# A change to a kernel

A Trainium2 kernel in raw Bass. Each change is traced through the code before it is run; then its result is given, and at the end why.

## The inputs

From the reference program:

~~~python
D_MODEL = 2048
BATCH = 1
SEQ = 256
DEPTH = 1
DEC_BATCH = 8
DEC_SEQ = 8
PAST_LEN = 2048
PAGE_SIZE = 128
NORM_EPS = 1e-6
RWKV_HEAD_DIM = 64
RWKV_WIDTH = D_MODEL // 2
RWKV_HEADS = RWKV_WIDTH // RWKV_HEAD_DIM
W_LORA = 96
A_LORA = 96
G_LORA = 256
RWKV_PROJ = 3 * RWKV_WIDTH + W_LORA + A_LORA + G_LORA
RWKV_GN_EPS = 64e-5
V_DIM = 128
MLA_WIDTH = D_MODEL - RWKV_WIDTH
MLA_HEADS = MLA_WIDTH // V_DIM
Q_LORA = 512
KV_LORA = 256
NOPE_DIM = 128
ROPE_DIM = 64
ROPE_THETA = 10000.0
MLA_SCALE = (NOPE_DIM + ROPE_DIM) ** -0.5
Q_BLOCK = 128
IN_PROJ = RWKV_PROJ + Q_LORA + KV_LORA + ROPE_DIM
MIX_WIDTH = RWKV_WIDTH + MLA_WIDTH
MEM_TOKENS = 256
MEM_HEADS = 4
MEM_HEAD_DIM = 128
MEM_WIDTH = MEM_HEADS * MEM_HEAD_DIM
MEM_SCALE = MEM_HEAD_DIM ** -0.5
N_GROUPS = 4
EXPERTS_PER_GROUP = 8
N_EXPERTS = N_GROUPS * EXPERTS_PER_GROUP
TOP_K = 2
EXPERT_FF = 512
MOE_BLOCK = 128
kernel_name = "hymba_rwkv7_mla_hmoe_step"
F32 = jnp.float32
~~~

The reference program's inputs, by name, type and shape:

~~~text
x_prompt: float32 [1, 256, 2048]
x_sample: float32 [8, 8, 2048]
mem_prompt: float32 [1, 256, 2048]
cache_kv_latent: float32 [1, 160, 128, 256]
cache_k_rope: float32 [1, 160, 128, 64]
cache_mem_k: float32 [1, 8, 256, 4, 128]
cache_mem_v: float32 [1, 8, 256, 4, 128]
state_rwkv: float32 [1, 8, 16, 64, 64]
state_rwkv_shift: float32 [1, 8, 3520]
page_table: int32 [8, 16]
ln_mix_g: float32 [1, 2048]
w_in: float32 [1, 2048, 4352]
rwkv_mu: float32 [1, 3520]
rwkv_w0: float32 [1, 1024]
rwkv_w_w2: float32 [1, 96, 1024]
rwkv_a0: float32 [1, 1024]
rwkv_w_a2: float32 [1, 96, 1024]
rwkv_w_g2: float32 [1, 256, 1024]
rwkv_k_k: float32 [1, 1024]
rwkv_k_a: float32 [1, 1024]
rwkv_r_k: float32 [1, 16, 64]
rwkv_gn_g: float32 [1, 1024]
rwkv_gn_b: float32 [1, 1024]
mla_q_norm_g: float32 [1, 512]
mla_w_qb: float32 [1, 512, 1536]
mla_kv_norm_g: float32 [1, 256]
mla_w_kvb: float32 [1, 256, 2048]
w_out: float32 [1, 2048, 2048]
ln_mem_g: float32 [1, 2048]
mem_norm_g: float32 [1, 2048]
w_mq: float32 [1, 2048, 512]
w_mk: float32 [1, 2048, 512]
w_mv: float32 [1, 2048, 512]
w_mo: float32 [1, 512, 2048]
ln_moe_g: float32 [1, 2048]
w_router_c: float32 [1, 2048, 4]
b_router_c: float32 [1, 4]
w_router_f: float32 [1, 2048, 32]
b_router_f: float32 [1, 32]
w_gate: float32 [1, 32, 2048, 512]
w_up: float32 [1, 32, 2048, 512]
w_down: float32 [1, 32, 512, 2048]
final_norm_g: float32 [2048]
~~~

## The kernel

This version passes the check below. Parts that the changes do not touch are left out, as marked.

~~~python
import math
from contextlib import ExitStack
import concourse.bass as bass
import numpy as np
from concourse import mybir
F32 = mybir.dt.float32
I32 = mybir.dt.int32
ALU = mybir.AluOpType
ACT = mybir.ActivationFunctionType
AX = mybir.AxisListType
D = 2048
DT = D // 128
SEQ, NB, ND = 256, 8, 8
TILE = (128, 128, NB * ND)
T = sum(TILE)
# ... lines 16 to 31 left out
CH = 32
SUB = 16
NCH = SEQ // CH
HP = 8
# ... lines 36 to 56 left out
        at, n = TABLE_AT[name]
# ... lines 58 to 107 left out
        at, n = VECTOR_AT[name]
        return self.vectors[:, at:at + n]
    def table(self, name):
        at, n = TABLE_AT[name]
        return self.tables_sb[:, at:at + n]
def load_front(nc, d, S):
    with ExitStack() as ctx:
# ... lines 115 to 120 left out
        cleared = sem("cleared"); rows_in = sem("vec_in"); x_in = [sem(f"x_in{i}") for i in range(3)]; prev_in = sem("prev_in"); tables_in = sem("tables_in"); ident_in = sem("ident_in")
# ... lines 122 to 127 left out
        at = [128 * i for i in range(3)]
        hT, xT = S.mix, S.xT
        squares = [S.xh[:, :, :].rearrange("p t n -> p (t n)")[:, D * e:D * e + D] for e in (0, 1, 0)]
        with nc.Block() as block:
# ... lines 132 to 184 left out
            def _(act):
# ... lines 186 to 191 left out
                for name, n in VECTORS[1:]:
                    r = VECTOR_AT[name][0]
                    src = d['rwkv_r_k'][0].rearrange("h n -> (h n)") if name == 'r_k' else d[names[name]][0]
# ... lines 195 to 223 left out
            def _(dve):
                def scale(i):
# ... lines 226 to 254 left out
                src = p_v[:, 0:224].rearrange("p (t b) -> p t b", b=8)
# ... lines 256 to 266 left out
def project_in(nc, d, S, outs):
    total = len(IN_TILES)
    MIXED = [s for s, (t, _, _) in enumerate(IN_TILES) if t < 28]
    with ExitStack() as ctx:
# ... lines 271 to 279 left out
        PAIR = 3 * T + E_W
        part = lambda i, n: lora[:, 2 * PAIR + T * i:2 * PAIR + T * i + n]
        cum, einv, bb = ([lora[:, PAIR * e + T * i:PAIR * e + T * i + T] for e in range(2)] for i in range(3))
# ... lines 283 to 290 left out
        high, low, done = sem("high"), sem("low"), sem("done"); parked = sem("xT_parked"); lora_in = sem("lora_in")
# ... lines 292 to 295 left out
        dst = [S.r[:, t, :] for t in range(8)] + [S.k[:, t, :] for t in range(8)] + [S.v[:, t, :] for t in range(8)] + [xw[:, 1, :], xa[:, :], xw[:, 2, :], xw[:, 3, :]] \
# ... lines 297 to 302 left out
        with nc.Block() as block:
# ... lines 304 to 455 left out
            def _(dve):
# ... lines 457 to 467 left out
                def front(j):
# ... lines 469 to 473 left out
                    dve.tensor_tensor_scan(cum[e], S.table("carry"), S.lw[:, j, :], 0.0, ALU.mult, ALU.add).then_inc(cum_made, 1)
                    dve.wait_ge(kp_part, j + 1)
                    dve.tensor_tensor(S.kp[:, j, :], S.kp[:, j, :], S.k[:, j, :], ALU.mult).then_inc(kp_made, 1)
# ... lines 477 to 479 left out
                    dve.scalar_tensor_tensor(nrm, S.r[:, j, :], r_k[:, j:j + 1], S.kp[:, j, :], ALU.mult, ALU.mult).then_inc(nrm_made, 1)
# ... lines 481 to 506 left out
                for s, (t, c, m) in enumerate(IN_TILES):
# ... lines 508 to 518 left out
                    elif t % 2:
                        dve.wait_ge(done, s + 1)
                        dve.wait_ge(other, t - 28)
                        dve.tensor_copy(dst[t], bank[0:m, 0:T]).then_inc(other, 1)
# ... lines 523 to 525 left out
                        finish_front(starts[s - 3])
FULL = HP * T
CHAIN = [(1, 0), (2, 3), (4, 5), (6, 7)] + [(0, 0)] * 5
FIN_ROUND = 4
# ... lines 530 to 545 stand in the diff
        if c == FIN_ROUND:
            uses += [(("fin", 0), "A"), (("fin", 1), "A")]
        if c >= FIN_ROUND and c < HP:
            uses.append((("cen", c - FIN_ROUND), "VA"))
# ... lines 550 to 570 left out
def rwkv_heads(nc, d, S, outs, sb):
    with ExitStack() as ctx:
# ... lines 573 to 576 left out
        at = {n: sum(w for _, w in names[:i]) for i, (n, _) in enumerate(names)}
        S.arena = sb("rw_arena", [128, sum(w for _, w in names)])
        S.at_X, S.at_solve = at["X"], at["solve"]
        eall = S.eall
        def flat(n, off, w):
            return S.arena[:, at[n] + off:at[n] + off + w]
# ... lines 583 to 585 left out
        rho, be, ka, al, bend = r, a, S.kp, S.al, lw
        pairs = lambda x: x.rearrange("p (m h n) -> p m h n", h=2, n=64)
        Ak = pairs(flat("epos", 0, 2048)); lower = flat("st_in", 0, 2048).rearrange("p (u z s) -> p u z s", z=2, s=CH); D_ = flat("tmp", 1536, 1024).rearrange("p (s u) -> p s u", s=CH)
        AkS = flat("epos", 2048, 256).rearrange("p (j n) -> p j n", j=HP)
        alflat = S.al.rearrange("p t n -> p (t n)"); aflat = S.a.rearrange("p t n -> p (t n)"); vflat = S.v.rearrange("p t n -> p (t n)"); lwflat = S.lw.rearrange("p t n -> p (t n)"); kpflat = S.kp[:, :, :].rearrange("p j t -> p (j t)")
        TN = alflat[:, 0:2048].rearrange("p (u z c) -> p u z c", z=4, c=SUB); TNS = alflat[:, 2048:2304].rearrange("p (j n) -> p j n", j=HP)
        W = {"be": flat("X", 0, 4096), "ke": S.arena[:, at["bb"]:at["bb"] + 4096]}
        WS = {"be": flat("X", 4096, 768).rearrange("p (j n) -> p j n", j=HP), "ke": kpflat[:, 0:768].rearrange("p (j n) -> p j n", j=HP)}
        units = {f: x.rearrange("p (m h n) -> p m h n", h=2, n=128) for f, x in W.items()}
        sides = {f: x.rearrange("p (m h z t) -> p m h z t", h=2, z=4, t=CH)[:, :, :, 0:4:3, :] for f, x in W.items()}
# ... lines 596 to 598 left out
        b_exp = vflat[:, 0:HP * 288].rearrange("p (j b n) -> p j b n", j=HP, b=4); k_exp = lwflat[:, 0:HP * 288].rearrange("p (j b n) -> p j b n", j=HP, b=4)
        Dl = flat("solve", 0, 3168).rearrange("p (b x) -> p b x", b=6)[:, :, 0:16 * CH].rearrange("p b (t s) -> p b t s", s=CH); tri = flat("solve", 0, CH * CH).rearrange("p (t s) -> p s t", t=CH)
        Tm = flat("solve", 3168, 1536).rearrange("p (b c s) -> p b c s", b=6, c=SUB); prod = flat("extra", 0, 512)
        DSm = flat("tmp", 2560, 256).rearrange("p (j s b) -> p j s b", j=HP, s=8); DSc = flat("tmp", 2816, 256).rearrange("p (s m) -> p s m", s=8)
# ... lines 603 to 614 stand in the diff
        st_out = [S.st_out, flat("einv", 0, 512)]
        bank = [ctx.enter_context(nc.psum_tensor(f"hb{i}", [128, 512], F32)) for i in range(8)]
        USES = head_uses()
        AT = {n: i for i, (n, _) in enumerate(USES)}
        count = lambda e, i: sum(e in x for _, x in USES[:i + 1])
        B = lambda n: bank[AT[n] % 8]
        filled = sem("rw_filled"); emptied = {"V": sem("rw_emptied_v"), "A": sem("rw_emptied_a")}
        names = ["bend_made", "kend_made", "cleared", "DS_summed", "laid", "multiplied", "solved", "turned_back", "lower_made", "tns_made", "spread_made", "Rk_masked", "exp_made", "R_exp_made", "mt_eye", "mts_eye", "g2_in", "biased", "g_maxed", "g_inverted", "scaled", "fin_out"]
        (bend_made, kend_made, cleared, DS_summed, laid, multiplied, solved, turned_back, lower_made, tns_made, spread_made, Rk_masked, exp_made, R_exp_made, mt_eye, mts_eye, g2_in, biased, g_maxed, g_inverted, scaled, fin_out) = (sem("rw_" + n) for n in names)
# ... lines 624 to 629 left out
        cut = lambda x, p: x.rearrange("p (j t) -> p j t", j=2 if p < 4 else HP)
# ... lines 631 to 635 left out
        def front_ends(eng, q):
            e = eall[:, 4 * q:4 * q + 4, :, :]
            for dst, src, made in ((bend, be, bend_made), (kend, ka, kend_made)):
                eng.tensor_tensor(pv(dst, q), pv(src, q), e[:, :, 0, :].unsqueeze(3).to_broadcast([128, 4, NCH, CH]), ALU.mult)
                eng.tensor_tensor(sv(dst, q), sv(src, q), e[:, :, 1, :].unsqueeze(3).to_broadcast([128, 4, NB, ND]), ALU.mult).then_inc(made, 1)
        full_of = lambda eng, n: eng.wait_ge(filled, AT[n] + 1)
        empty_of = lambda eng, e, n: eng.wait_ge(emptied[e], count(e, AT[n]))
        with nc.Block() as block:
            @block.sync
            def _(sp):
                def load(p):
                    for jj in range(2):
                        for h in range(2):
                            sp.dma_start(st_in[p][64 * jj:64 * jj + 64, :, 64 * h:64 * h + 64], state[:, 4 * p + 2 * jj + h, :, :].rearrange("b v k -> v b k")).then_inc(st_loaded[p], 16)
                full_of(sp, ("off", 1))
                load(0)
# ... lines 652 to 657 stand in the diff
                for j in range(HP):
                    sp.wait_ge(emptied["A"], count("A", AT[("st", j, 1)]))
                    for h in range(2):
                        sp.dma_start(state_out[:, 2 * j + h, :, :].rearrange("b v k -> v b k"), st_out[j % 2][64 * h:64 * h + 64, :].rearrange("v (b k) -> v b k", b=NB)).then_inc(st_stored[j % 2], 16)
# ... lines 662 to 667 left out
            def _(pool):
                pool.memset(DSc, 0.0).then_inc(cleared, 1)
                pool.memset(flat("solve", 3168, 1440), 0.0).then_inc(cleared, 1)
                pool.wait_ge(cleared, 2)
# ... lines 672 to 682 stand in the diff
                        empty_of(pool, "A", ("Rk", q, h))
# ... lines 684 to 697 stand in the diff
                    js = slice(4 * u, 4 * u + 4)
                    pool.tensor_tensor(mts[:, js, :, 0:64], eye.to_broadcast([128, 4, NB, 64]), eall[:, js, 1, :].unsqueeze(3).to_broadcast([128, 4, NB, 64]), ALU.mult).then_inc(mts_eye, 1)
# ... lines 700 to 707 stand in the diff
                empty_of(pool, "V", ("KS", 1))
                sample_R("ke", k_exp)
            @block.tensor
            def _(pe):
                def both(m, q, lhs, rhs):
                    for h in range(2):
                        free(pe, (m, q, h))
                    for jj in range(4):
                        j = 4 * q + jj
                        for i in range(2):
                            for x, h in ((0, 0), (1, 1), (1, 0), (0, 1)):
                                hk, t = slice(64 * h, 64 * h + 64), slice(128 * i + 64 * x, 128 * i + 64 * x + 64)
                                ins = pe.matmul(B((m, q, h))[64 * x:64 * x + 64, 128 * jj + 64 * i:128 * jj + 64 * i + 64], lhs[hk, j, t], rhs[hk, j, t], start=True, stop=True)
                                if jj == 3 and i == 1 and (x, h) in ((1, 0), (0, 1)):
                                    ins.then_inc(filled, 1)
                def sample(n, lhs, rhs):
                    free(pe, n)
                    for j in range(HP):
                        for x in range(2):
                            for h in range(2):
                                hk, t = slice(64 * h, 64 * h + 64), slice(SEQ + 32 * x, SEQ + 32 * x + 32)
                                ins = pe.matmul(B(n)[64 * h + 32 * x:64 * h + 32 * x + 32, 32 * j:32 * j + 32], lhs[hk, j, t], rhs[hk, j, t], start=True, stop=True)
                    ins.then_inc(filled, 1)
                def turn(f, n, x):
# ... lines 732 to 734 left out
                            ins = pe.transpose(B((f, n))[:, 128 * m:128 * m + 128], x[:, 2 * n + m // 2, 128 * (m % 2):128 * (m % 2) + 128], ident)
                    else:
                        for j in range(HP):
                            for h in range(2):
# ... lines 739 to 754 stand in the diff
                        pe.wait_ge(bend_made, 2)
                    if n[0] in pair and n[1] == "S":
                        sample(n, *pair[n[0]])
                    elif n[0] in pair and n[2] == 0:
                        both(n[0], n[1], *pair[n[0]])
# ... lines 760 to 766 stand in the diff
                        for h in range(2):
                            for x in range(2):
                                xx, o = slice(64 * x, 64 * x + 64), 16 * (2 * (m - 8 * u) + h)
                                ins = pe.matmul(B(("off", u))[xx, o:o + 16], lower[xx, 2 * m + h, :, :].rearrange("p z s -> p (z s)"), Bt[xx, 2 * m + h, :], start=True, stop=True)
                    ins.then_inc(filled, 1)
# ... lines 772 to 775 left out
                for u in range(2):
# ... lines 777 to 783 left out
                    ins.then_inc(filled, 1)
                Zs = units["be"]
                def by_pairs(n, j, lhs):
                    free(pe, (n, j))
                    for i in range(2):
                        for h in range(2):
                            for x in range(2):
                                xx, o = slice(64 * x, 64 * x + 64), 128 * (2 * i + h)
                                ins = pe.matmul(B((n, j))[xx, o:o + 128], lhs(xx, 2 * j + i, h), Zs[xx, 2 * j + i, h, :], start=True, stop=True)
                    ins.then_inc(filled, 1)
                def by_samples(n, u, lhs):
                    free(pe, (n, u))
                    for jj in range(4):
                        for g in range(4):
                            gg = slice(32 * g, 32 * g + 32)
                            ins = pe.matmul(B((n, u))[gg, 96 * jj:96 * jj + 96], lhs[gg, 4 * u + jj, :], WS["be"][gg, 4 * u + jj, :], start=True, stop=True)
                    ins.then_inc(filled, 1)
# ... lines 801 to 803 left out
                for j in range(HP):
                    empty_of(pe, "V", ("join", j // 4))
                    by_pairs("Z", j, lambda p, m, h: TN[p, 2 * m + h, :, :].rearrange("p z c -> p (z c)"))
# ... lines 807 to 820 stand in the diff
                        for jj in range(4):
                            m = 2 * (4 * q + jj) + i
                            for h in range(2):
                                for g in range(4):
                                    gg, lo = slice(32 * g, 32 * g + 32), 32 * (g % 2)
# ... lines 826 to 831 stand in the diff
                        free(pe, ("N", q, g))
                    for jj in range(4):
                        for i in range(2):
                            m = 2 * (4 * q + jj) + i
                            o = 128 * jj + 64 * i
                            for h in range(2):
                                for g in range(4):
                                    gg = slice(32 * g, 32 * g + 32)
                                    ins = pe.matmul(B(("N", q, g))[64 * h:64 * h + 64, o:o + 64], units["ke"][gg, m, h, 32:96], rows["v"][gg, m, 64 * h:64 * h + 64], start=True, stop=True)
                                    if (jj, i, h) == (3, 1, 1):
                                        ins.then_inc(filled, 1)
                for q in range(2):
                    for x in range(2):
                        free(pe, ("Yl", q, x))
                    for jj in range(4):
                        for i in range(2):
                            m = 2 * (4 * q + jj) + i
                            o = 128 * jj + 64 * i
                            for x, h in ((1, 1), (0, 0), (0, 1), (1, 0)):
                                hk, xx = slice(64 * h, 64 * h + 64), slice(64 * x, 64 * x + 64)
                                ins = pe.matmul(B(("Yl", q, x))[hk, o:o + 64].rearrange("p (z t) -> p z t", z=2), rows["v"][xx, m, 64 * h:64 * h + 64], sides["ke"][xx, m, h, :, :], start=True, stop=True)
                                if (jj, i) == (3, 1) and x != h:
                                    ins.then_inc(filled, 1)
                def maps(j):
# ... lines 856 to 860 left out
                    ins.then_inc(filled, 1)
                    for n in range(2):
                        free(pe, ("mts", j, n))
                    for n in range(2):
# ... lines 865 to 867 left out
                        ins.then_inc(filled, 1)
                def states(j):
# ... lines 870 to 872 left out
                    if j == 0:
                        pe.wait_ge(exp_made, 8)
                        pe.wait_ge(R_exp_made, 2)
                    for n in range(2):
                        for h in range(2):
                            gg, hk = slice(64 * h + 32 * n, 64 * h + 32 * n + 32), slice(64 * h, 64 * h + 64)
                            pe.matmul(B(("st", j, n))[hk, 0:288], rowsS["v"][gg, j, :], k_exp[gg, j, :, :].rearrange("p b n -> p (b n)"), start=True, stop=False)
                    for n in range(2):
                        empty_of(pe, "V", ("mts", j, n))
                        for b in range(4):
                            for h in range(2):
                                hk = slice(64 * h, 64 * h + 64)
                                ins = pe.matmul(B(("st", j, n))[hk, 72 * b:72 * b + 72], sig0[j % 2][hk, 64 * (4 * n + b):64 * (4 * n + b) + 64], mts[hk, j, 4 * n + b, :], start=False, stop=(b == 3))
                        ins.then_inc(filled, 1)
                pe.wait_ge(exp_made, 4)
                pe.wait_ge(R_exp_made, 1)
                def chain(c):
                    free(pe, ("ch", c))
                    empty_of(pe, "V", ("ch", c - 1) if c >= 2 else ("MR", 1, 1, 3))
                    if c == 1:
                        empty_of(pe, "A", ("N", 1, 3))
# ... lines 894 to 900 stand in the diff
                    if c == 1:
                        empty_of(pe, "A", ("Yl", 1, 1))
                    for j in range(HP):
                        for h in range(2):
                            hk = slice(64 * h, 64 * h + 64)
                            ins = pe.matmul(B(("yp", c))[hk, CH * j:CH * j + CH], S.nn[hk, c - 1, j, :], rho[hk, j, CH * c:CH * c + CH], start=True, stop=True)
                    ins.then_inc(filled, 1)
                sg = S.sg
                gate_w = lambda t, j: w_g2[:, t, 128 * j:128 * j + 128]
                def gates(j):
# ... lines 911 to 914 left out
                    ins.then_inc(filled, 1)
                def finals():
                    empty_of(pe, "V", ("ch", NCH - 1))
                    for u in range(2):
# ... lines 919 to 921 left out
                        ins.then_inc(filled, 1)
                def centre(p):
# ... lines 924 to 928 left out
                    pe.matmul(B(("cen", p))[:, :], S.table("centre"), piece(y, p), start=True, stop=True).then_inc(filled, 1)
                def spread(p):
# ... lines 931 to 934 left out
                    ins.then_inc(filled, 1)
                def inverses(p):
# ... lines 937 to 941 left out
                    ins.then_inc(filled, 1)
# ... lines 943 to 973 left out
            def _(act):
                done = lambda ins: ins.then_inc(emptied["A"], 1)
                def plain(n):
# ... lines 977 to 983 stand in the diff
                        done(act.copy(tok[n[0]][:, 512 * n[1]:512 * n[1] + 512], src))
                    elif n[1] < 4:
                        done(act.copy(units[n[0]][:, 4 * n[1]:4 * n[1] + 4, :, 32:96], src.rearrange("p (m h n) -> p m h n", h=2, n=64)))
                    else:
                        done(act.copy(WS[n[0]][:, :, 0:64], src.rearrange("p (j n) -> p j n", n=64)))
# ... lines 989 to 995 stand in the diff
                for z in range(4):
                    act.activation(TN[:, :, z, :], Nt, ACT.Copy, scale=quarter[:, z:z + 1]).then_inc(spread_made, 1)
                for n in range(5):
                    plain(("ke", n))
# ... lines 1000 to 1021 left out
                def state(j):
                    if j >= 2:
                        act.wait_ge(st_stored[j % 2], 32 * (j // 2))
                    for n in range(2):
                        full_of(act, ("st", j, n))
                        src = B(("st", j, n))[:, 0:288].rearrange("p (b n) -> p b n", b=4)
# ... lines 1028 to 1035 left out
                act.wait_ge(cleared, 5)
                for c in range(HP + 1):
# ... lines 1038 to 1051 left out
                    if c == 1:
                        act.wait_ge(exp_made, 8)
                        act.wait_ge(R_exp_made, 2)
# ... lines 1055 to 1061 left out
                roots(4)
            @block.vector
            def _(dve):
                done = lambda ins: ins.then_inc(emptied["V"], 1)
# ... lines 1066 to 1093 stand in the diff
                    k_[0] += 1
                    dve.tensor_tensor(tmp, known, coefficients, ALU.mult).then_inc(multiplied, 1)
                    dve.wait_ge(multiplied, k_[0])
                    return dve.tensor_reduce(dst, tmp, AX.X, ALU.add)
                for t in range(1, SUB):
                    n, w = (6, 8) if t < 8 else (2, SUB)
                    part = prod[:, 0:n * w * w].rearrange("p (b c s) -> p b c s", b=n, c=w)[:, :, 0:t, 0:t]
                    solve(t, Tm[:, 0:n, 0:t, t], Dl[:, 0:n, t, 0:t].unsqueeze(2).to_broadcast([128, n, t, t]), Tm[:, 0:n, 0:t, 0:t], part).then_inc(solved, 1)
                    if t >= 2 and pending:
                        evict(pending.pop(0))
                    dve.wait_ge(solved, t)
                for n in pending:
# ... lines 1106 to 1112 stand in the diff
                spread_off(0)
                dve.transpose(Ts, Tm[:, 2:6, 0:8, 0:8].rearrange("p b c t -> p c b t")).then_inc(turned_back, 1)
                spread_off(1)
                dve.wait_ge(turned_back, 3)
                dve.tensor_tensor(TNS.rearrange("p j (b t) -> p j b t", b=4), Ts[:, :, 0:HP].rearrange("p c j -> p j c").unsqueeze(2).to_broadcast([128, HP, 4, 8]),
                                  S.table("own4").unsqueeze(1).unsqueeze(3).to_broadcast([128, HP, 4, 8]), ALU.mult).then_inc(tns_made, 1)
# ... lines 1119 to 1123 left out
                        ins = dve.scalar_tensor_tensor(o, B(("join", u))[:, 0:256].rearrange("p (u c) -> p u c", c=SUB), quarter[:, z + 1:z + 2], o, ALU.mult, ALU.add)
                    done(ins)
                for j in range(1, HP, 2):
                    full_of(dve, ("Z", j))
# ... lines 1128 to 1133 stand in the diff
                    full_of(dve, ("K", j))
                    o = W["ke"][:, 512 * j:512 * j + 512]
                    done(dve.tensor_tensor(o, o, B(("K", j))[:, :], ALU.add))
                for u in range(2):
# ... lines 1138 to 1154 stand in the diff
                    done(dve.tensor_tensor(o, o, B(("ch", c))[:, :], ALU.add))
                def output(c):
                    full_of(dve, ("yp", c))
                    o = y[:, :, CH * c:CH * c + CH]
# ... lines 1159 to 1165 left out
                def normalise(p):
# ... lines 1167 to 1171 left out
                    js = (2 * p, 2 * p + 1) if p < 4 else range(HP)
# ... lines 1173 to 1177 left out
                    dve.wait_ge(scaled, 2 * p + len(js))
# ... lines 1179 to 1205 left out
def mla_project(nc, d, S, outs):
    with ExitStack() as ctx:
# ... lines 1208 to 1230 left out
        at = {output: k for k, output in enumerate(outputs)}
        with nc.Block() as block:
            @block.sync
            def _(sp):
# ... lines 1235 to 1239 left out
                for i, n in enumerate(TILE):
                    sp.wait_ge(tok_copied, 2 * (i + 1))
                    for o, src in ((0, S.c_tok), (1, S.kp_tok)):
                        dst = outs[2 + o][0, 0, 128 * i:128 * i + 128, :] if i < 2 else outs[8 + o][0].rearrange("b t n -> (b t) n")
# ... lines 1244 to 1401 left out
def mla_prompt(nc, d, S):
    with ExitStack() as ctx:
# ... lines 1404 to 1412 left out
        with nc.Block() as block:
# ... lines 1414 to 1460 left out
            def _(dve):
# ... lines 1462 to 1466 left out
                def largest(g):
                    i, w = GROUPS[g][0], 128 * (GROUPS[g][0] + 1)
                    dve.wait_ge(scored, g + 1)
                    src = p_s[g % 2][:, :].rearrange("p (x n) -> p x n", x=4)
# ... lines 1471 to 1520 left out
    S.pages = sb("page_numbers", [1, NB * NPG], I32)
    S.lat = [sb(f"lat{i}", [128, NPG, KVL]) for i in range(NBUF)]; S.rope = [sb(f"rope{i}", [128, NPG, ROPE]) for i in range(NBUF)]
    S.table_in = S.semaphore(nc, "page_table_in"); S.sp_in = [S.semaphore(nc, f"pages_in_sp{i}") for i in range(NBUF)]; S.pool_in = [S.semaphore(nc, f"pages_in_pool{i}") for i in range(NBUF)]
# ... lines 1524 to 1527 left out
        for cache, dst, which in loads:
# ... lines 1529 to 2047 left out
        S.wmo_in = [sem(f"wmo_in{i}") for i in range(4)]
# ... lines 2049 to 2204 left out
    before = sum(n for _, _, n in S.still_parts[g][:k])
    at, first, n = S.still_parts[g][k]
    sp.dma_start(at[:, FF * first:FF * first + FF * n], w_granule(d, 4 + g % 2, STILLS[g // 2])[:, FF * before:FF * before + FF * n]).then_inc(S.still_in[g], 16)
def still_tile(S, g, t):
    for at, first, n in S.still_parts[g]:
# ... lines 2210 to 2212 left out
def memory_out_and_route(nc, d, S):
    T = S.T
    with ExitStack() as ctx:
# ... lines 2216 to 2219 left out
        w_router, bias, xT, ident = S.w_router, S.router_bias, S.xT, S.ident
# ... lines 2221 to 2235 left out
        before = S.tables_sb[:, TABLE_W - 128:TABLE_W]
# ... lines 2237 to 2246 left out
        with nc.Block() as block:
# ... lines 2248 to 2353 left out
            def _(dve):
# ... lines 2355 to 2369 left out
                uses = {6: 0, 7: 1, 8: 2, 10: 3, 11: 4, 12: 5, 14: 6, 15: 7}
# ... lines 2371 to 2442 left out
def experts(nc, d, S, ident):
    with ExitStack() as ctx:
# ... lines 2445 to 2462 left out
        halves = S.x2_dram.rearrange("t (h n) -> (t h) n", h=2)
# ... lines 2464 to 2698 left out
def combine(nc, d, S, outs):
    with ExitStack() as ctx:
# ... lines 2701 to 2705 left out
        with nc.Block() as block:
            @block.sync
            def _(sp):
                for i, n in enumerate(TILE):
# ... lines 2710 to 2712 left out
                    dst = outs[0][0, 128 * i:128 * i + 128, :] if i < 2 else outs[1].rearrange("b t n -> (b t) n")
                    sp.dma_start(dst, y[i][0:n, :]).then_inc(stored, 16)
                sp.wait_ge(stored, 48)
            @block.scalar
            def _(act):
                act.activation(ss[:, 0, 3:4], S.eps[:, :], ACT.Sqrt).then_inc(squared, 1)
                for i, n in enumerate(TILE):
# ... lines 2720 to 2723 left out
                    act.activation(ss[0:n, i, 1:2], ss[0:n, i, 0:1], ACT.Sqrt, bias=S.eps[0:n, :], scale=1.0 / D).then_inc(root, 1)
# ... lines 2725 to 2727 left out
                act.activation(y[2][0:n, D // 2:], gained[0:n, :], ACT.Copy, scale=ss[0:n, 2, 2:3]).then_inc(ready[1], 1)
# ... lines 2729 to 2740 left out
def build(nc, d, outs):
    with ExitStack() as ctx:
        sb = lambda n, s, t=F32: ctx.enter_context(nc.sbuf_tensor(n, s, t))
        sem = lambda n: ctx.enter_context(nc.semaphore(n))
        S = Shared()
        S.T = T
        S.x2_dram = nc.dram_tensor("x2_dram", [T, D], F32).ap()
        S.xT_dram = nc.dram_tensor("xT_dram", [128, DT * T], F32).ap()
        S.tables_sb = sb("tables_sb", [128, TABLE_W]); S.vectors = sb("vectors", [128, 256]); S.eps = sb("eps", [128, 1])
        S.ident = S.table("ident")
        S.slot_of = sb("slot_of", [128, 2 * SL]); S.no_row = sb("no_row", [128, 1]); S.row_base = sb("row_base", [128, 1]); S.row_of = sb("row_of", [128, 3, NE, 4])
        S.pos_of = sb("pos_of", [128, 3, NE + 1]); S.most = sb("most", [128, 1], I32); S.shift = sb("shift", [128, 1])
        S.shifted = sem("shifted"); S.w_in = [sem(f"w_in_e{g}") for g in range(6)]
        low = sb("low", [128, 3 * D]); S.low_row = low
        at = [0]
# ... lines 2756 to 2761 left out
        S.qa, S.kv, S.kr, S.k, S.sg, S.st_out = part(128, 4, T), part(128, 2, T), part(64, T), part(128, 8, T), part(128, 2, T), part(128, 512)
        at[0] = 0
        S.mem_kT, S.mem_v, S.mem_q = part(128, MEMH, MEM), part(128, 2, 512), part(128, MEMH, T)
        S.mem_o = S.tables_sb[:, TABLE_AT["centre"][0]:TABLE_AT["centre"][0] + MEMH * T].rearrange("p (h n) -> p h n", h=MEMH)
        S.o_lat = low[:, 0:2 * MH * T].rearrange("p (c h n) -> p c h n", c=2, h=MH)
        S.probT_s = low[:, 2 * MH * T:2 * MH * T + 1024].rearrange("p (j n) -> p j n", j=8)
        S.h3 = low[:, :].rearrange("p (i t q) -> p i t q", i=3, t=DT)
        with ExitStack() as c1:
            sb1 = lambda n, s, t=F32: c1.enter_context(nc.sbuf_tensor(n, s, t))
            mix = sb1("mix", [128, DT, T])
# ... lines 2772 to 2779 stand in the diff
                    S.prev = sb3("mix_prev", [128, 28, NB]); S.raw_in = [S.semaphore(nc, f"raw_in{i}") for i in range(RAWS)]
                    load_front(nc, d, S)
                    project_in(nc, d, S, outs)
                with ExitStack() as c3:
# ... lines 2784 to 2790 left out
            with ExitStack() as c2:
                sb2 = lambda n, s, t=F32: c2.enter_context(nc.sbuf_tensor(n, s, t))
# ... lines 2793 to 2827 left out
def kernel(**inputs):
# ... lines 2829 to 2836 left out
    outs = [nc.dram_tensor(f"out_{i}_dram", shape, F32, kind="ExternalOutput").ap() for i, shape in enumerate(OUTPUTS)]
# ... lines 2838 to 2840 left out
~~~

## The check

Each version is built for the chip and then run in the instruction-level simulator with its race detector on. The run must end, and the outputs must be finite and agree with the reference within bounds. A version can fail by a data race, a semaphore race, a deadlock, NaN or inf, wrong values, a read of memory that it has not written, or a refusal by the build. The simulator fills memory that was never written with NaN and refuses most reads of bytes that still belong to an earlier tile.

## Change 1, to the kernel above

~~~diff
--- before.py
+++ after.py
@@ -530,16 +530,16 @@
 GATES = [(), (0,), (1,), (2,), (3,), (4,), (5, 6), (7,), ()]
 def head_uses():
     uses = []
-    uses += [(("DS",), "V"), (("D", 0), "A"), (("D", 1), "A")]
+    uses += [(("DS",), "V")] + [(("D", h, x), "AV") for x in range(2) for h in range(2)]
     both = lambda m, q, e: [((m, q, h), e) for h in range(2)]
     turns = lambda f, *ns: [((f, n), "A") for n in ns]
     uses += both("Rb", 0, "V") + turns("v", 0, 1) + both("Rb", 1, "V") + turns("v", 2, 3) + [(("Rb", "S"), "V")] + turns("v", 4) + turns("al", 0)
-    uses += both("Ak", 0, "V") + turns("al", 1, 2) + both("Ak", 1, "V") + turns("al", 3, 4) + [(("Ak", "S"), "V")]
+    uses += turns("al", *range(1, 5))
     uses += both("Rk", 0, "A") + turns("be", 0, 1) + both("Rk", 1, "A") + turns("be", 2, 3) + [(("Rk", "S"), "V")] + turns("be", 4)
     uses += [(("off", u), "V") for u in range(2)] + turns("ke", *range(5)) + [(("join", u), "V") for u in range(2)]
     uses += [(("Z", j), "AV"[j % 2]) for j in range(HP)] + [(("ZS", u), "AV"[u]) for u in range(2)]
-    uses += [(("K", j), "V") for j in range(HP)] + [(("KS", u), "V") for u in range(2)]
-    uses += [(("MR", q, i, g), "V") for q in range(2) for i in range(2) for g in range(4)]
+    maps_and_responses = lambda q: [(("MR", q, i, g), "V") for i in range(2) for g in range(4)]
+    uses += maps_and_responses(0) + [(("K", j), "V") for j in range(HP)] + [(("KS", u), "V") for u in range(2)] + maps_and_responses(1)
     uses += [(("N", q, g), "A") for q in range(2) for g in range(4)] + [(("Yl", q, x), "A") for q in range(2) for x in range(2)]
     for c in range(HP + 1):
         first, second = CHAIN[c]
@@ -603,12 +603,12 @@
         Bt = flat("solve", 0, 512).rearrange("p (u t) -> p u t", t=SUB); Nt = flat("solve", 512, 512).rearrange("p (u c) -> p u c", c=SUB); Ts = flat("solve", 1024, 256).rearrange("p (c l) -> p c l", c=8)
         off = flat("tmp", 1536, 2048).rearrange("p (u z t) -> p u z t", z=4, t=SUB); quarter = S.table("quarter")
         mts = flat("solve", 0, HP * 576).rearrange("p (j b n) -> p j b n", j=HP, b=NB)
-        S.mt = S.arena[:, at["cum"]:at["cum"] + 4096].rearrange("p (j c n) -> p j c n", j=HP, c=NCH)
+        mt = [x.rearrange("p (j c n) -> p j c n", j=4, c=NCH) for x in (flat("cum", 0, 2048), flat("tmp", 1536, 2048))]
         S.nn = flat("X", 0, 4096).rearrange("p (c j n) -> p c j n", c=NCH, j=HP)
         assert at["epos"] == at["cum"] + FULL and HP * 336 >= 2560 and at["tmp"] == at["bb"] + FULL and FULL + 1536 == 4096
         S.y = y = S.al
-        sig0 = [flat("tmp", 2560 + 512 * i, 512) for i in range(2)];
-        st_in = [x.rearrange("p (b n) -> p b n", b=NB) for x in (flat("st_in", 0, 1024), flat("st_in", 1024, 1024), S.arena[:, at["cum"] + 4096:at["cum"] + 5120], flat("tmp", 1536, 1024))]
+        sig0 = [flat("epos", 512 * i, 512) for i in range(2)];
+        st_in = [x.rearrange("p (b n) -> p b n", b=NB) for x in (flat("st_in", 0, 1024), flat("st_in", 1024, 1024), S.arena[:, at["cum"] + 4096:at["cum"] + 5120], flat("X", 4096, 1024))]
         w_g2 = flat("bb", 0, 2048).rearrange("p (t n) -> p t n", t=2); fin = flat("tmp", 0, 1024)[0:64, :]
         gate = S.kp; sqg = aflat; cen = [flat("X", 512 * i, 512) for i in range(5)]; inv_g = [flat("tmp", 1280 + 16 * i, 16)[0:64, :] for i in range(5)]
         gn_eps = sb("gn_eps", [64, 1])
@@ -652,6 +652,8 @@
                 load(1)
                 full_of(sp, ("KS", 1))
                 load(2)
+                sp.wait_ge(exp_made, 4)
+                sp.wait_ge(R_exp_made, 1)
                 load(3)
                 full_of(sp, ("Yl", 1, 1))
                 sp.dma_start(w_g2, d['rwkv_w_g2'][0].rearrange("(t p) n -> p t n", p=128)).then_inc(g2_in, 16)
@@ -672,11 +674,10 @@
                 pool.memset(Tm.rearrange("p b c s -> p b (c s)")[:, 0:2, 0:SUB * SUB:SUB + 1], 1.0).then_inc(cleared, 1)
                 pool.memset(Tm.rearrange("p b c s -> p b (c s)")[:, 2:6, 0:8 * SUB:SUB + 1], 1.0).then_inc(cleared, 1)
                 pool.memset(gn_eps[:, :], GN_EPS).then_inc(cleared, 1)
+                pool.memset(lower[:, :, :, SUB:CH], 0.0).then_inc(cleared, 1)
                 front_ends(pool, 1)
-                empty_of(pool, "A", ("D", 1))
-                pool.tensor_tensor(lower, D_.rearrange("p s u -> p u s").unsqueeze(2).to_broadcast([128, 32, 2, CH]), S.table("lower64").rearrange("p (z s) -> p z s", z=2).unsqueeze(1).to_broadcast([128, 32, 2, CH]), ALU.mult).then_inc(lower_made, 1)
                 pool.wait_ge(laid, 2)
-                pool.wait_ge(lower_made, 1)
+                pool.wait_ge(lower_made, 2)
                 pool.memset(off, 0.0).then_inc(cleared, 1)
                 for q in range(2):
                     for h in range(2):
@@ -684,14 +685,14 @@
                         x = sides["ke"][:, 8 * q:8 * q + 8, h, :, :]
                         pool.tensor_tensor(x, x, S.table("upto64").rearrange("p (z t) -> p z t", z=2).unsqueeze(1).to_broadcast([128, 8, 2, CH]), ALU.mult).then_inc(Rk_masked, 1)
                 eye = S.table("eye2").unsqueeze(1).unsqueeze(1)
-                def chunk_eyes(js):
-                    n = js.stop - js.start
-                    pool.tensor_tensor(S.mt[:, js, :, :], eye.to_broadcast([128, n, NCH, 64]), eall[:, js, 0, :].unsqueeze(3).to_broadcast([128, n, NCH, 64]), ALU.mult).then_inc(mt_eye, 1)
+                def chunk_eyes(q):
+                    pool.tensor_tensor(mt[q], eye.to_broadcast([128, 4, NCH, 64]), eall[:, 4 * q:4 * q + 4, 0, :].unsqueeze(3).to_broadcast([128, 4, NCH, 64]), ALU.mult).then_inc(mt_eye, 1)
                 def sample_R(f, x_exp):
                     pool.tensor_copy(x_exp[:, :, :, 64:72], WS[f][:, :, 64:96].rearrange("p j (b t) -> p j b t", b=4)).then_inc(R_exp_made, 1)
                 full_of(pool, ("ke", 4))
-                chunk_eyes(slice(0, 5))
+                chunk_eyes(0)
                 full_of(pool, ("join", 1))
+                chunk_eyes(1)
                 pool.wait_ge(spread_made, 4)
                 pool.wait_ge(tns_made, 1)
                 for u in range(2):
@@ -700,8 +701,6 @@
                 empty_of(pool, "A", ("ZS", 0))
                 empty_of(pool, "V", ("ZS", 1))
                 sample_R("be", b_exp)
-                full_of(pool, ("KS", 1))
-                chunk_eyes(slice(5, 8))
                 for u in range(2):
                     js = slice(4 * u, 4 * u + 4)
                     pool.tensor_copy(mts[:, js, :, 64:72], rho[:, js, SEQ:T].rearrange("p j (b t) -> p j b t", b=NB)).then_inc(mts_eye, 1)
@@ -739,16 +738,21 @@
                                 hk = slice(64 * h, 64 * h + 64)
                                 ins = pe.matmul(B((f, n))[hk, 64 * j:64 * j + 64], x[hk, j, SEQ:T], ident[hk, hk], start=True, stop=True)
                     ins.then_inc(filled, 1)
+                for j in range(HP):
+                    for x in range(2):
+                        for h in range(2):
+                            hk, t = slice(64 * h, 64 * h + 64), slice(SEQ + 32 * x, SEQ + 32 * x + 32)
+                            ins = pe.matmul(B(("DS",))[64 * h + 32 * x:64 * h + 32 * x + 32, 64 * j:64 * j + 64].rearrange("p (f s) -> p f s", f=2), al[hk, j, t], S.rate_key[hk, :, j, t], start=True, stop=True)
+                ins.then_inc(filled, 1)
                 for m in range(16):
-                    if m == 8:
-                        sample(("DS",), al, be)
                     for g in range(4):
                         for h in range(2):
                             hk, t = slice(64 * h, 64 * h + 64), slice(128 * (m % 2) + 32 * g, 128 * (m % 2) + 32 * g + 32)
-                            ins = pe.matmul(B(("D", h))[32 * g:32 * g + 32, 32 * m:32 * m + 32], al[hk, m // 2, t], be[hk, m // 2, t], start=True, stop=True)
-                            if (m, g) == (15, 3):
+                            o = 64 * (m % 8)
+                            ins = pe.matmul(B(("D", h, m // 8))[32 * g:32 * g + 32, o:o + 64].rearrange("p (f s) -> p f s", f=2), al[hk, m // 2, t], S.rate_key[hk, :, m // 2, t], start=True, stop=True)
+                            if (m % 8, g) == (7, 3):
                                 ins.then_inc(filled, 1)
-                pair = {"Rk": (ka, rho), "Rb": (be, rho), "Ak": (al, ka)}
+                pair = {"Rk": (ka, rho), "Rb": (be, rho)}
                 feature = {"v": v, "al": al, "be": bend, "ke": kend}
                 for n, _ in USES[AT[("Rb", 0, 0)]:AT[("off", 0)]]:
                     if n == ("al", 0):
@@ -760,7 +764,7 @@
                     elif n[0] in feature:
                         turn(n[0], n[1], feature[n[0]])
                 pe.wait_ge(turned_back, 1)
-                pe.wait_ge(lower_made, 1)
+                pe.wait_ge(lower_made, 2)
                 for u in range(2):
                     free(pe, ("off", u))
                     for m in range(8 * u, 8 * u + 8):
@@ -807,14 +811,7 @@
                 pe.wait_ge(tns_made, 1)
                 for u in range(2):
                     by_samples("ZS", u, TNS)
-                empty_of(pe, "V", ("Ak", "S"))
-                for j in range(HP):
-                    empty_of(pe, "AV"[j % 2], ("Z", j))
-                    by_pairs("K", j, lambda p, m, h: Ak[p, m, h, :])
-                for u in range(2):
-                    empty_of(pe, "AV"[u], ("ZS", u))
-                    by_samples("KS", u, AkS)
-                for q in range(2):
+                def maps_and_responses(q):
                     for i in range(2):
                         for g in range(4):
                             free(pe, ("MR", q, i, g))
@@ -826,6 +823,17 @@
                                     ins = pe.matmul(B(("MR", q, i, g))[64 * h:64 * h + 64, 96 * jj:96 * jj + 96], rows["al"][gg, m, 64 * h:64 * h + 64], Zs[gg, m, h, lo:lo + 96], start=True, stop=True)
                                     if (jj, h) == (3, 1):
                                         ins.then_inc(filled, 1)
+                for j in range(HP):
+                    empty_of(pe, "AV"[j % 2], ("Z", j))
+                maps_and_responses(0)
+                for h in range(2):
+                    empty_of(pe, "V", ("D", h, 1))
+                for j in range(HP):
+                    by_pairs("K", j, lambda p, m, h: Ak[p, m, h, :])
+                for u in range(2):
+                    empty_of(pe, "AV"[u], ("ZS", u))
+                    by_samples("KS", u, AkS)
+                maps_and_responses(1)
                 for q in range(2):
                     empty_of(pe, "V", ("K", 4 * q + 3))
                     for g in range(4):
@@ -894,7 +902,7 @@
                     for j in range(HP):
                         for h in range(2):
                             hk = slice(64 * h, 64 * h + 64)
-                            ins = pe.matmul(B(("ch", c))[hk, 64 * j:64 * j + 64], S.mt[hk, j, c, :], S.nn[hk, c - 1, j, :], start=True, stop=True)
+                            ins = pe.matmul(B(("ch", c))[hk, 64 * j:64 * j + 64], mt[j // 4][hk, j % 4, c, :], S.nn[hk, c - 1, j, :], start=True, stop=True)
                     ins.then_inc(filled, 1)
                 def outputs(c):
                     free(pe, ("yp", c))
@@ -977,7 +985,7 @@
                     src = B(n)[:, :]
                     full_of(act, n)
                     if n[0] == "D":
-                        done(act.copy(D_[:, :, n[1]:32:2], src.rearrange("p (m s) -> p s m", s=CH)))
+                        done(act.copy(D_[:, :, 16 * n[2] + n[1]:16 * n[2] + 16:2], src.rearrange("p (m f s) -> p f s m", f=2, s=CH)[:, 0, :, :]))
                     elif n[0] == "Rk":
                         done(act.copy(sides["ke"][:, 8 * n[1]:8 * n[1] + 8, n[2], :, :], src.rearrange("p (m z t) -> p m z t", z=2, t=CH)))
                     elif n[0] in tok:
@@ -989,7 +997,14 @@
                 def expand(x_exp, f):
                     for b in range(4):
                         act.activation(x_exp[:, :, b, 0:64], WS[f][:, :, 0:64], ACT.Copy, scale=S.table("own4")[:, b:b + 1]).then_inc(exp_made, 1)
-                for n, e in USES[:AT[("off", 0)]]:
+                for n, e in USES[:AT[("Rb", 0, 0)]]:
+                    if "A" in e:
+                        plain(n)
+                act.wait_ge(cleared, 6)
+                empty_of(act, "A", ("D", 1, 1))
+                for z in range(2):
+                    act.activation(lower[:, :, z, 0:SUB], D_[:, 0:SUB, :].rearrange("p s u -> p u s"), ACT.Copy, scale=quarter[:, 2 * z + 1:2 * z + 2]).then_inc(lower_made, 1)
+                for n, e in USES[AT[("Rb", 0, 0)]:AT[("off", 0)]]:
                     if e == "A":
                         plain(n)
                 act.wait_ge(turned_back, 2)
@@ -1066,28 +1081,29 @@
                 front_ends(dve, 0)
                 dve.wait_ge(cleared, 5)
                 full_of(dve, ("DS",))
-                done(dve.tensor_tensor(DSm, B(("DS",))[:, 0:256].rearrange("p (j b s) -> p j s b", j=HP, b=4), S.table("own4").unsqueeze(1).unsqueeze(1).to_broadcast([128, HP, 8, 4]), ALU.mult))
+                inS = B(("DS",))[:, :].rearrange("p (j f b s) -> p f j s b", j=HP, f=2, b=4)
+                dve.tensor_tensor(AkS.rearrange("p j (b s) -> p j s b", b=4), inS[:, 1], S.table("after8").rearrange("p (b s) -> p s b", b=4).unsqueeze(1).to_broadcast([128, HP, 8, 4]), ALU.mult)
+                done(dve.tensor_tensor(DSm, inS[:, 0], S.table("own4").unsqueeze(1).unsqueeze(1).to_broadcast([128, HP, 8, 4]), ALU.mult))
                 empty_of(dve, "V", ("DS",))
                 dve.tensor_reduce(DSc[:, :, 0:HP].rearrange("p s j -> p j s"), DSm, AX.X, ALU.add).then_inc(DS_summed, 1)
                 dve.wait_ge(DS_summed, 1)
                 dve.transpose(Dl[:, 2:6, 0:8, 0:8].rearrange("p b t s -> p s b t"), DSc).then_inc(laid, 1)
-                empty_of(dve, "A", ("D", 1))
+                empty_of(dve, "A", ("D", 1, 1))
                 dve.transpose(tri, D_).then_inc(laid, 1)
                 def evict(n):
                     full_of(dve, n)
                     if n[1] == "S":
-                        m = S.table("after8" if n[0] == "Ak" else "upto8")
                         if n[0] == "Rk":
                             dve.wait_ge(kend_made, 2)
-                        dst = AkS if n[0] == "Ak" else WS["be" if n[0] == "Rb" else "ke"][:, :, 64:96]
-                        done(dve.tensor_tensor(dst, B(n)[:, 0:256].rearrange("p (j t) -> p j t", j=HP), m.unsqueeze(1).to_broadcast([128, HP, 32]), ALU.mult))
+                        done(dve.tensor_tensor(WS["be" if n[0] == "Rb" else "ke"][:, :, 64:96], B(n)[:, 0:256].rearrange("p (j t) -> p j t", j=HP), S.table("upto8").unsqueeze(1).to_broadcast([128, HP, 32]), ALU.mult))
                         return
-                    src, at_ = B(n)[:, :], slice(8 * n[1], 8 * n[1] + 8)
-                    if n[0] == "Ak":
-                        done(dve.tensor_tensor(Ak[:, at_, n[2], :], src.rearrange("p (m n) -> p m n", n=64), S.table("after64").unsqueeze(1).to_broadcast([128, 8, 64]), ALU.mult))
+                    src, halves = B(n)[:, :], lambda x: S.table(x).rearrange("p (z t) -> p z t", z=2).unsqueeze(1).to_broadcast([128, 8, 2, CH])
+                    if n[0] == "D":
+                        empty_of(dve, "A", n)
+                        done(dve.tensor_tensor(Ak[:, 8 * n[2]:8 * n[2] + 8, n[1], :].rearrange("p m (z s) -> p m z s", z=2), src.rearrange("p (m f s) -> p f m s", f=2, s=CH)[:, 1].unsqueeze(2).to_broadcast([128, 8, 2, CH]), halves("after64"), ALU.mult))
                     else:
-                        done(dve.tensor_tensor(sides["be"][:, at_, n[2], :, :], src.rearrange("p (m z t) -> p m z t", z=2, t=CH), S.table("upto64").rearrange("p (z t) -> p z t", z=2).unsqueeze(1).to_broadcast([128, 8, 2, CH]), ALU.mult))
-                pending = [n for n, e in USES[AT[("Rb", 0, 0)]:AT[("off", 0)]] if e == "V"]
+                        done(dve.tensor_tensor(sides["be"][:, 8 * n[1]:8 * n[1] + 8, n[2], :, :], src.rearrange("p (m z t) -> p m z t", z=2, t=CH), halves("upto64"), ALU.mult))
+                pending = [n for n, e in USES[:AT[("off", 0)]] if "V" in e and n not in (("DS",), ("Rk", "S"))]
                 k_ = [0]
                 dve.wait_ge(laid, 2)
                 def solve(t, dst, coefficients, known, tmp):
@@ -1106,7 +1122,8 @@
                     evict(n)
                 dve.transpose(Bt.rearrange("p u t -> p t u"), Tm[:, 0:2, :, :].rearrange("p b c t -> p t b c")).then_inc(turned_back, 1)
                 dve.transpose(Nt.rearrange("p u c -> p c u"), Tm[:, 0:2, :, :].rearrange("p b c t -> p c b t")).then_inc(turned_back, 1)
-                dve.wait_ge(cleared, 6)
+                evict(("Rk", "S"))
+                dve.wait_ge(cleared, 7)
                 def spread_off(u):
                     full_of(dve, ("off", u))
                     done(dve.tensor_tensor(off[:, 16 * u:16 * u + 16, 1:4:2, :], B(("off", u))[:, 0:256].rearrange("p (u t) -> p u t", t=SUB).unsqueeze(2).to_broadcast([128, 16, 2, SUB]), quarter[:, 0:4:2].unsqueeze(1).unsqueeze(3).to_broadcast([128, 16, 2, SUB]), ALU.mult))
@@ -1128,6 +1145,18 @@
                     done(dve.tensor_copy(W["be"][:, 512 * j:512 * j + 512], B(("Z", j))[:, :]))
                 full_of(dve, ("ZS", 1))
                 done(dve.tensor_copy(WS["be"][:, 4:8, :].rearrange("p j n -> p (j n)"), B(("ZS", 1))[:, 0:384]))
+                def add_maps(q):
+                    dve.wait_ge(mt_eye, q + 1)
+                    for i in range(2):
+                        for g in range(4):
+                            full_of(dve, ("MR", q, i, g))
+                            src, c = B(("MR", q, i, g))[:, 0:384].rearrange("p (j n) -> p j n", j=4), 4 * i + g
+                            to_M, to_R = (slice(32, 96), slice(0, 32)) if g % 2 == 0 else (slice(0, 64), slice(64, 96))
+                            o = mt[q][:, :, c, :]
+                            dve.tensor_tensor(o, o, src[:, :, to_M], ALU.add)
+                            o = r[:, 4 * q:4 * q + 4, CH * c:CH * c + CH]
+                            done(dve.tensor_tensor(o, o, src[:, :, to_R], ALU.add))
+                add_maps(0)
                 dve.wait_ge(Rk_masked, 4)
                 empty_of(dve, "A", ("ke", 4))
                 for j in range(HP):
@@ -1138,17 +1167,7 @@
                     full_of(dve, ("KS", u))
                     o = WS["ke"][:, 4 * u:4 * u + 4, :].rearrange("p j n -> p (j n)")
                     done(dve.tensor_tensor(o, o, B(("KS", u))[:, 0:384], ALU.add))
-                for q in range(2):
-                    dve.wait_ge(mt_eye, q + 1)
-                    for i in range(2):
-                        for g in range(4):
-                            full_of(dve, ("MR", q, i, g))
-                            src, c = B(("MR", q, i, g))[:, 0:384].rearrange("p (j n) -> p j n", j=4), 4 * i + g
-                            to_M, to_R = (slice(32, 96), slice(0, 32)) if g % 2 == 0 else (slice(0, 64), slice(64, 96))
-                            o = S.mt[:, 4 * q:4 * q + 4, c, :]
-                            dve.tensor_tensor(o, o, src[:, :, to_M], ALU.add)
-                            o = r[:, 4 * q:4 * q + 4, CH * c:CH * c + CH]
-                            done(dve.tensor_tensor(o, o, src[:, :, to_R], ALU.add))
+                add_maps(1)
                 def link(c):
                     full_of(dve, ("ch", c))
                     o = S.nn[:, c, :, :].rearrange("p j n -> p (j n)")
@@ -2772,8 +2791,8 @@
             S.mix, S.r, S.lw = mix, mix[:, 0:8, :], mix[:, 8:16, :]
             with ExitStack() as c2:
                 sb2 = lambda n, s, t=F32: c2.enter_context(nc.sbuf_tensor(n, s, t))
-                va = sb2("rw_va", [128, DT, T]); S.v, S.a = va[:, 0:8, :], va[:, 8:16, :]; S.xT = va
-                S.kp, S.al = sb2("rw_kp", [128, HP, T]), sb2("rw_al", [128, HP, T]); S.eall = sb2("e_all", [128, HP, 2, NCH])
+                vak = sb2("rw_vak", [128, 3 * HP, T]); S.v, S.a, S.kp = vak[:, 0:8, :], vak[:, 8:16, :], vak[:, 16:24, :]; S.xT = vak[:, 0:DT, :]; S.rate_key = vak[:, 8:24, :].rearrange("p (f j) t -> p f j t", f=2)
+                S.al = sb2("rw_al", [128, HP, T]); S.eall = sb2("e_all", [128, HP, 2, NCH])
                 with ExitStack() as c3:
                     sb3 = lambda n, s, t=F32: c3.enter_context(nc.sbuf_tensor(n, s, t))
                     S.xh, S.xl = sb3("x_high", [128, DT, T], FR), sb3("x_low", [128, DT, T], FR); S.raw = [sb3(f"w_in_raw{i}", [128, DT, 128]) for i in range(RAWS)]
~~~

### Trace

**Step 1. Inventory, in the diff's order.**
- `head_uses`: D becomes four uses tagged "AV", the Ak uses go, and MR q=0 moves ahead of K.
- Buffers: `mt` is split into cum 0:2048 and tmp 1536:3584. `sig0` moves to epos 0:1024 and `st_in[3]` to X 4096:5120.
- sync: `load(3)` waits on `exp_made` and `R_exp_made`.
- Pool: `lower` gets a memset of its right half, `lower_made` becomes 2, `chunk_eyes` runs per q, and the wait on KS 1 goes.
- PE: DS and D use the rhs `S.rate_key` (f=0 is a, f=1 is kp). MR is wrapped in a function and reordered, and `mt[j // 4]` is read.
- ACT: D copy takes half the bank, and two activations make `lower`.
- DVE: AkS comes from DS, Ak from D, `evict(("Rk","S"))` comes late, `cleared` 7 is awaited, and `add_maps` is split.
- build: `vak` holds v, a and kp.

**Step 2. Numbering.** DS is 0. D(0,0), D(1,0), D(0,1), D(1,1) are 1 to 4. Rb 0 is 5,6; v 7,8; Rb 1 9,10; v 11,12; RbS 13; v4 14; al 15-19. Rk 0 is 20,21; be 22,23; Rk 1 24,25; be 26,27; RkS 28; be4 29; off 30,31; ke 32-36; join 37,38. Z is 39-46, ZS 47,48, MR0 49-56, K 57-64, KS 65,66, MR1 67-74, N 75-82. Does PE fill in that order? DS increments once after its loops. D increments at `(m % 8, g) == (7, 3)`, h=0 then h=1, at m=7 and m=15. That gives 1,2,3,4. Later, PE calls MR0, K, KS, MR1, N, so the orders agree.

**Step 3. V order.** DVE does DS, then pops D×4, Rb×4, RbS at t=2..10, nine entries against fourteen trips. RkS, off, join, odd Z, ZS 1, MR0, K, KS, MR1 follow. `count("V", ...)` counts the same sequence. The A order is D×4, then v, al and the rest; `"A" in e` catches the "AV" entries and the second loop starts at Rb.

**Step 4. Can the solve loop deadlock?** Use 9 reuses bank 1, which needs D(0,0) released by both engines. DVE releases it at t=2, after `empty_of(dve, "A", ("D", 1, 1))`, and awaits use 9 only at t=8. Use 13 needs Rb use 5, released at t=6, and is awaited at t=10. RkS (28) is evicted after the solve; its bank's next user is 36, while `spread_off` needs only 30 and 31, whose banks ACT frees. The PE wait `turned_back` 1 is met by a transpose before that eviction. There is no cycle. `free` itself is left out; "VA" tags already existed in `cen`.

**Step 5. PSUM collisions.** The Trainium skill (PSUM) says reads by two engines of one bank and quadrant collide. ACT and DVE both read D. DVE evicts behind `empty_of(dve, "A", n)`, and ACT's lower activations read only SBUF. In DS, h picks different output quadrants (64h+32x); in D, h picks different banks. Two row tiles never share a bank and quadrant.

**Step 6. Values of D, Ak, AkS.** A D bank column is 64m'+32f+s. ACT takes f=0 as [s, m'] into `16x+h : 16x+16 : 2`; with x=1, h=1 that is u=17..31, eight entries, equal to 2(8+m')+h. DVE takes f=1 as [8,32], repeats it over z, and multiplies by after64. Row 32g+t holds same-chunk products only. Does the old 64-wide product keep cross-chunk terms? Decays are per chunk of CH=32, and `sides` keeps z halves under the upto mask, so the mask should be block-diagonal; the table's own lines are left out. AkS reads `inS[:, 1]` with the mask permuted from (b s) to s b, matching the destination. Both operands fill [128,8,8,4]; the DVE inputs have one PSUM tensor each.

**Step 7. `lower`.** ACT writes s<16, scaled by quarter columns 1 and 3; Pool zeros s≥16. Is the old mask the same? `off` keeps only quarters 0 and 2 of the output rows, so columns s≥16 are discarded anyway, and the contraction wants rows t≥16 of half z. This agrees. The activations wait for `cleared` 6, and Pool reaches its sixth increment before any wait on ACT. `off` overlays D_ and DSc; its memset waits `laid` 2 and `lower_made` 2. It is the seventh increment, awaited as 7.

**Step 8. `mt`.** mt[0] is written after ke 4 is full, within the cum span the old eyes already covered. mt[1] covers exactly `off` (tmp 1536:3584), whose last use should be the join matmuls; `full_of(pool, ("join", 1))` closes it. W["ke"] ends at tmp 1536. `mt_eye` reaches 1 then 2, as add_maps waits. The chain waits on MR(1,1,3) from V, so both halves are complete.

**Step 9. `sig0` over Ak.** Its writes follow a bank filled in the chain phase, whose number exceeds KS, so every PE read of Ak has retired. st_in[2] starts at epos 1536, clear of 1024.

**Step 10. `st_in[3]` over WS["be"] (X 4096:4864).** Readers are ZS, KS, the four expand activations and `sample_R("be")`. The sync waits KS 1, `exp_made` 4 and `R_exp_made` 1; PE uses the same pair before its chain. X's declared width is left out, so whether 5120 fits cannot be seen. `S.nn` and Zs stop at 4096.

**Step 11. Removed waits.** PE's wait on Ak S is replaced by V waits on D(h,1). The AkS write has no increment, but precedes the DS release on the same FIFO engine, as the first operation of `front_ends` does. Pool's lost KS wait guarded the eyes in epos; mts in solve follows spread_made 4, tns_made 1 and join 1, so Bt, Nt and Ts are dead. MR0 waits for all Z evictions, does not touch WS, and `add_maps(0)` updates rho only in prompt columns, whose Rb and Rk reads are long finished.

**Step 12. kp reads and late RkS.** The kp bytes under WS["ke"] are overwritten only after RkS is full, behind every D and Rk read, and `kend_made` 2 covers front_ends.

**Step 13. `vak`.** 24×320 columns equal the old 16×320+8×320, so space is unchanged. `rate_key` splits (f j) of slots 8..23 as a, kp. `S.xT` and `S.kp` become views; printed uses slice them.

**Step 14. Weighing.** No fault follows from the printed lines. The residual doubts are X's width and unseen uses of the renamed buffers. The riskiest new access is `load(3)` over WS["be"], closed by `sp.wait_ge(exp_made, 4)` and `sp.wait_ge(R_exp_made, 1)`. The forecast is a pass.

Verdict before the run: it passes the check (chance of passing: 84 in 100).

### Result

The version passed the check. It also gave the right result on a Trainium2 chip.

## Why change 1 passed

A near version deadlocked:

~~~text
DeadlockException: Deadlock detected!
simulate(): machine quiescent with 24 timeline(s) still parked — deadlock:
  core 0 I-3264: parked on SemWait { wait: SyncWait { sync_type: semaphore, id: 162, ant_name: Some("rw_filled"), wait_mode: sem_ge_imm, wait_value: Some(32), wait_reg: None }, receive_overhead_ns: 0 }
  core 0 I-3328: parked on SemWait { wait: SyncWait { sync_type: semaphore, id: 169, ant_name: Some("rw_laid"), wait_mode: sem_ge_imm, wait_value: Some(2), wait_reg: None }, receive_overhead_ns: 8 }
[cut]
~~~

From that version to this one:

~~~diff
--- before.py
+++ after.py
@@ -531,5 +531,5 @@
 def head_uses():
     uses = []
-    uses += [(("D", h, 0), "AV") for h in range(2)] + [(("DS",), "V")] + [(("D", h, 1), "AV") for h in range(2)]
+    uses += [(("DS",), "V")] + [(("D", h, x), "AV") for x in range(2) for h in range(2)]
     both = lambda m, q, e: [((m, q, h), e) for h in range(2)]
     turns = lambda f, *ns: [((f, n), "A") for n in ns]
@@ -739,12 +739,11 @@
                                 ins = pe.matmul(B((f, n))[hk, 64 * j:64 * j + 64], x[hk, j, SEQ:T], ident[hk, hk], start=True, stop=True)
                     ins.then_inc(filled, 1)
+                for j in range(HP):
+                    for x in range(2):
+                        for h in range(2):
+                            hk, t = slice(64 * h, 64 * h + 64), slice(SEQ + 32 * x, SEQ + 32 * x + 32)
+                            ins = pe.matmul(B(("DS",))[64 * h + 32 * x:64 * h + 32 * x + 32, 64 * j:64 * j + 64].rearrange("p (f s) -> p f s", f=2), al[hk, j, t], S.rate_key[hk, :, j, t], start=True, stop=True)
+                ins.then_inc(filled, 1)
                 for m in range(16):
-                    if m == 8:
-                        for j in range(HP):
-                            for x in range(2):
-                                for h in range(2):
-                                    hk, t = slice(64 * h, 64 * h + 64), slice(SEQ + 32 * x, SEQ + 32 * x + 32)
-                                    ins = pe.matmul(B(("DS",))[64 * h + 32 * x:64 * h + 32 * x + 32, 64 * j:64 * j + 64].rearrange("p (f s) -> p f s", f=2), al[hk, j, t], S.rate_key[hk, :, j, t], start=True, stop=True)
-                        ins.then_inc(filled, 1)
                     for g in range(4):
                         for h in range(2):
~~~

The easiest place to break is the order of the "V" releases. `empty_of` waits for `count(e, AT[n])`, so it counts every earlier "V" use in `head_uses`, not only the named bank. The vector engine releases DS first and then runs `empty_of(dve, "V", ("DS",))`, before any D eviction. Here `uses += [(("DS",), "V")]` stands first, so the count is 1, and the release just made meets it.

In the near version D(0,0) and D(1,0), both "AV", stood before DS, so the count was 3. The vector stream had made one release; the other two come from `evict`, behind that same wait on the same stream. It blocked itself.

The message fits. Neither `laid` transpose is issued, so a wait for `rw_laid` 2 (likely Pool's) stays parked. `rw_filled` 32 is `("off", 1)`, use 31 in both versions, likely the wait ahead of `load(0)`. The PE stream cannot get there, since `turned_back` needs the vector engine.

Moving the DS matmuls ahead of the `m` loop keeps the fill order equal to the new list. The rule comes from the code; the message shows the stall.

The trace in hindsight. The forecast was right. Step 3 decides it: DVE "does DS, then pops D×4", and `count("V", ...)` "counts the same sequence". The trace never quotes the wait on DS or works out its value of 1, so the risk is closed by order alone. Step 2 supports it with the fill order.

Recounted: nine pops at t=2 to 10, fourteen trips, use 9 on bank 1, the seventh `cleared` increment from the `off` memset, and `off` at 30 and 31 all hold.

Step 4 left `free` unseen, step 6 the mask tables, step 9 the writes of `sig0`, and step 10 the width of X. The pass settles the width and shows no fault at the others.

To carry over. When a bank-use list is reordered and its release waits count all earlier uses by an engine, recompute each wait's value and check that the engine waiting on its own releases has already issued that many.
